# A change to a kernel

A Trainium2 kernel in raw Bass. Each change is traced through the code before it is run; then its result is given, and at the end why.

## The inputs

From the reference program:

~~~python
D_MODEL = 1024
BATCH = 1
SEQ = 128
DEPTH = 2
DEC_BATCH = 1
DEC_SEQ = 256
PAST_LEN = 128
GRID_W = 64
N_BRANCH = 4
BRANCH_W = D_MODEL // 4
POOL_GROUPS = 4
POOL_GC = BRANCH_W // POOL_GROUPS
POOL_WINDOWS = (2, 4, 8, 16)
DA_HEADS = 4
DA_HD = BRANCH_W // DA_HEADS
DA_D = DA_HD // 2
FT_GROUPS = 4
FT_GC = BRANCH_W // FT_GROUPS
MLA_HEADS = 4
MLA_NOPE = 64
MLA_ROPE = 32
MLA_V = 64
MLA_QK = MLA_NOPE + MLA_ROPE
Q_LORA = 192
KV_LORA = 128
FFN_HIDDEN = 2816
CONV_W = 3
ROPE_BASE = 10000.0
EPS = 1e-6
Q_BLOCK = 128
GATE_COLS = N_BRANCH * D_MODEL
POOL_COLS = BRANCH_W
DA_COLS = 3 * DA_HEADS * DA_HD
FT_COLS = BRANCH_W
MLA_COLS = Q_LORA + KV_LORA + MLA_ROPE
IN_COLS = GATE_COLS + POOL_COLS + DA_COLS + FT_COLS + MLA_COLS
IN_SPLITS = [GATE_COLS, GATE_COLS + POOL_COLS, GATE_COLS + POOL_COLS + DA_COLS,
             GATE_COLS + POOL_COLS + DA_COLS + FT_COLS]
kernel_name = 'hybrid_diffusion_prefix_trunk_step'
~~~

The reference program's inputs, by name, type and shape:

~~~text
x_prompt: float32 [1, 128, 1024]
x_sample: float32 [1, 256, 1024]
c: float32 [1, 1024]
c_ctx: float32 [1024]
cache_diff_k: float32 [1, 2, 128, 4, 64]
cache_diff_v: float32 [1, 2, 128, 4, 64]
cache_mla_ckv: float32 [1, 2, 128, 128]
cache_mla_krope: float32 [1, 2, 128, 32]
w_ada: float32 [2, 1024, 6144]
b_ada: float32 [2, 6144]
g_norm1: float32 [2, 1024]
g_norm2: float32 [2, 1024]
w_in: float32 [2, 1024, 5728]
pool_w: float32 [2, 4, 64, 64]
pool_scale: float32 [2, 256]
diff_qnorm: float32 [2, 32]
diff_knorm: float32 [2, 32]
diff_lambda: float32 [2, 4, 32]
diff_subln: float32 [2, 64]
mla_qa_norm: float32 [2, 192]
w_uq: float32 [2, 192, 384]
mla_kv_norm: float32 [2, 128]
w_ukv: float32 [2, 128, 512]
mla_qnorm: float32 [2, 96]
mla_knorm: float32 [2, 96]
w_branch: float32 [2, 4, 256, 1024]
w_out: float32 [2, 1024, 1024]
w_up: float32 [2, 1024, 5632]
conv_w: float32 [2, 3, 5632]
conv_b: float32 [2, 5632]
w_down: float32 [2, 2816, 1024]
~~~

## The kernel

This version passes the check below. Parts that the changes do not touch are left out, as marked.

~~~python
import math
from contextlib import ExitStack
import concourse.bass as bass
from concourse import mybir
F32 = mybir.dt.float32
F32R = mybir.dt.float32r
ACT = mybir.ActivationFunctionType
ALU = mybir.AluOpType
AX = mybir.AxisListType.X
P = 128
D = 1024
KD = D // P
DEPTH = 2
CTX, LAT, PAST = 128, 256, 128
GAP = 2
L0 = CTX + GAP
TOK = CTX + GAP + LAT
GRID_W = 64
HEADS = 4
HD = 64
DAD = 32
QKW = 96
NOPE, ROPE, VW = 64, 32, 64
QL, KVL = 192, 128
FFN = 2816
FB = FFN // P
EPS = 1e-6
WINDOWS = (2, 4, 8, 16)
UNIT = KD * P
SLOTS = 4
U_MIX, U_GATE, U_BR, U_OUT, U_UP, U_DN = 13, 32, 8, 8, 2 * FB, 3 * KD
G0 = U_MIX
B0 = G0 + U_GATE
# ... lines 34 to 36 left out
UNITS = D0 + U_DN
SLOT_USES = [len(range(s, UNITS, SLOTS)) for s in range(SLOTS)]
ADA = 48
HEAD, ADA_M, ADA_S, ADA_E = 16, 32, 40, 48
HEAD_PARTS = ((0, 4), (4, 8), (8, 12), (12, 14), (14, 16))
ADA_STEP = [1, 1, 2] * 4 + [0] + [1] * 11
ADA_TAIL = 3
STRIP = 32
PREP_GATES = 8
STEPS = 24
MIX = ["xa0", "xa1", "q0", "q1", "k0", "k1", "v0", "v1", "xc0", "xc1", "cq", "ckv", "cqr"]
PJ = {n: i for i, n in enumerate(("xa0", "xa1", "xc0", "xc1", "q0", "q1", "k0", "k1", "cq", "ckv", "cqr"))}
SPLIT_ORDER = (0, 1, 4, 5, 2, 3, 6, 7)
PCOL, _n = {}, 0
for _name, _w in (("g1", 8), ("g2", 8), ("b_ada", ADA), ("conv_w", 3 * 2 * FB), ("conv_b", 2 * FB),
                  ("pool_scale", 2), ("qn", 1), ("kn", 1), ("subln", 1), ("one_minus_init", 1),
                  ("lam_init", 1), ("lam", 4 * DAD), ("qa_a", 1), ("qa_b", 1), ("kvn", 1),
# ... lines 54 to 57 left out
PW = _n
CCOL = {n: (i * P, (i + 1) * P) for i, n in enumerate(("ones", "ident", "ones32", "ones64", "rot"))}
# ... lines 60 to 62 left out
CW = 11 * P
TP_C, TP_L = 0, 4 * CTX
TF_C = TP_L + 4 * 2 * LAT
TF_L = TF_C + 2 * CTX
TW = TF_L + 2 * 2 * LAT
HC = 2 * PAST + HEADS * HD + PAST + PAST
ACT_OWN, DVE_OWN = 19, 178
class Links:
    def __init__(self, eng, sem, per_layer):
        self.eng, self.sem, self.per, self.n = eng, sem, per_layer, 0
        self.layer, self.loop, self.step = 0, 0, 0
    def __call__(self, ins):
        self.n += 1
        return ins.then_inc(self.sem, 1)
    def wait(self):
        self.eng.wait_ge(self.sem, self.layer * self.per + self.loop * self.step + self.n)
    def begin(self, index, step):
        self.loop, self.step, self.start = index, step, self.n
    def end(self, times):
        assert self.n - self.start == self.step, (self.n - self.start)
        self.n += self.step * (times - 1)
        self.loop = self.step = 0
def program(nc, stream, ada_w, params, caches, consts, time_consts, x_in, cond,
            y_out, k_out, v_out, ckv_out, krope_out):
    ctx = ExitStack()
    with ctx:
        def tile(name, width, offset, dt=F32, parts=P):
            offset = -(-offset // 32) * 32
            return nc.alloc_sbuf_tensor_at(name, [parts, width], dt, offset=offset), offset + 4 * width
        def sem(name):
            return ctx.enter_context(nc.semaphore(name))
        def blocks(t, width=TOK):
            return t[:, :].rearrange("p (k t) -> p k t", t=width)
        o = nc.sbuf_base
# ... lines 97 to 111 left out
        par, o = tile("params", PW, o)
        cn, o = tile("consts", CW, o)
        ca, o = tile("cached", HC, o)
        wide_t, o = tile("wide", KD * TOK, o)
# ... lines 116 to 126 left out
        rs_t, o = tile("rstd", 4 * (TOK + PAST), o)
        z_t, o = tile("pool_z", 3 * 2 * P, o)
# ... lines 129 to 133 left out
        br_t, o = tile("branch", 8 * TOK, o)
# ... lines 135 to 145 left out
        brh_t, o = tile("branch_hi", 6 * TOK, att, F32R)
# ... lines 147 to 159 left out
        x, ahi, alo, wide = blocks(x_t), blocks(ahi_t), blocks(alo_t), blocks(wide_t)
        mhi, mlo, br, pj = blocks(mhi_t), blocks(mlo_t), blocks(br_t), blocks(pj_t)
        brl, brh = blocks(brl_t), blocks(brh_t)
# ... lines 163 to 172 left out
        branch_hi = [brh[:, SPLIT_ORDER.index(b)] if b < 6 else ahi[:, b] for b in range(8)]
        branch_bank = [[bank_of % 7 for bank_of in range(4 * d, 4 * d + 4)] for d in range(KD)]
# ... lines 175 to 177 left out
        rs = blocks(rs_t, TOK + PAST)
# ... lines 179 to 185 left out
        EPSC, NEGLAM, GSUB = small[:, 0:1], small[:, 1:2], small[:, 2:3]
        def pc(name, a=0, b=None, p0=0, p1=P):
            lo, hi = PCOL[name]
            return par[p0:p1, lo + a:(hi if b is None else lo + b)]
        def cc(name, p0=0, p1=P, a=0, b=None):
            lo, hi = CCOL[name]
            return cn[p0:p1, lo + a:(hi if b is None else lo + b)]
        bank = [ctx.enter_context(nc.psum_tensor(f"bank{i}", [P, 512], F32)) for i in range(8)]
        RANGES = ((0, CTX, 0), (L0, TOK, 1))
        TILES = (0, L0, L0 + P)
        raw_loaded = [sem(f"raw_loaded{s}") for s in range(SLOTS)]
        ada_loaded = [sem(f"ada_loaded{s}") for s in range(2)]
        head_loaded = [sem(f"head_loaded{n}") for n in range(len(HEAD_PARTS))]
        x_loaded = sem("x_loaded")
        cond_loaded, ones_loaded, consts_loaded, par_loaded = (
            sem(n) for n in ("cond_loaded", "ones_loaded", "consts_loaded", "par_loaded"))
        tc_loaded, stored, y_stored = sem("tc_loaded"), sem("stored"), sem("y_stored")
        hi_ready, lo_ready, unit_done, ada_done = sem("hi_ready"), sem("lo_ready"), sem("unit_done"), sem("ada_done")
        act_own, dve_own, pool_own = sem("act_own"), sem("dve_own"), sem("pool_own")
# ... lines 205 to 208 left out
        mix_out, gate_ready = sem("mix_out"), sem("gate_ready")
        lam_prod, lam_exp = sem("lam_prod_ready"), sem("lam_exp")
        psq, pss, prs = sem("prep_sq"), sem("prep_ss"), sem("prep_rstd")
        da_normed, ckv_normed, rot_done, da_roped = sem("da_normed"), sem("ckv_normed"), sem("rot_done"), sem("da_roped")
        uq_done, uq_out, uqsq, uqss, uqrs, uq_normed = (
            sem(n) for n in ("uq_done", "uq_out", "uq_sq", "uq_ss", "uq_rstd", "uq_normed"))
        uk_done, uk_out, kr_copied, uksq, ukss, ukrs, uk_normed = (
            sem(n) for n in ("uk_done", "uk_out", "kr_copied", "uk_sq", "uk_ss", "uk_rstd", "uk_normed"))
        vm_done, vm_out, mrot_done, mla_roped = sem("vm_done"), sem("vm_out"), sem("mrot_done"), sem("mla_roped")
        tm1_done, tm1_out, tm2_done, tm2_out = sem("tm1_done"), sem("tm1_out"), sem("tm2_done"), sem("tm2_out")
        scores_done, nm_ready, exp_done, probs_ready, turned, turned_out, av_done, av_out = (
            sem(n) for n in ("scores_done", "negmax_ready", "exp_done", "probs_ready", "turned", "turned_out",
                             "av_done", "av_out"))
        subsq, subss, subrs, sub_out = sem("sub_sq"), sem("sub_ss"), sem("sub_rstd"), sem("sub_out")
        br_hi, br_lo = sem("branch_hi"), sem("branch_lo")
        br_done, gated_ready, merged_ready, mrg_hi, mrg_lo = (
            sem(n) for n in ("branch_done", "gated_ready", "merged_ready", "merged_hi", "merged_lo"))
        x1_ready, x2_ready = sem("x1_ready"), sem("x2_ready")
        tap1, conv_g, conv_v, mlp_tanh, mlp_full, mlp_hi, mlp_lo = (
            sem(n) for n in ("tap1", "conv_gate", "conv_val", "mlp_tanh", "mlp_full", "mlp_hi", "mlp_lo"))
        FROM = 1
        block = ctx.enter_context(nc.Block())
        @block.sync
        def _(sp):
            def load_head(a, at):
                part = next(n for n, (a0, a1) in enumerate(HEAD_PARTS) if a0 <= a < a1)
                sp.dma_start(head[a], ada_w[at, :, :].rearrange("a p n -> (a p) n")).then_inc(head_loaded[part], 16)
            sp.dma_start(cond_t[:, :], cond).then_inc(cond_loaded, 16)
            sp.dma_start(cn[:, 0:P], consts[:, 0:P]).then_inc(ones_loaded, 16)
            for a in range(HEAD):
                if a == 4:
                    sp.dma_start(x_t[:, :], x_in).then_inc(x_loaded, 16)
                load_head(a, slice(a, a + 1))
            sp.dma_start(cn[:, P:CW], consts[:, P:CW]).then_inc(consts_loaded, 16)
            with sp.Fori(0, DEPTH) as l:
                def load_ada(a):
                    sp.wait_ge(ada_done, l * ADA + a - 1)
                    sp.dma_start(ada[a % 2][:, :], ada_w[bass.ds(l * (ADA - HEAD) + DEPTH * HEAD + a - HEAD, 1), :, :].rearrange("a p n -> (a p) n")
                                 ).then_inc(ada_loaded[a % 2], 16)
                def load_unit(u, i=0):
                    sp.wait_ge(unit_done, FROM + l * UNITS + i * SLOTS + max(u - SLOTS + 1, 0))
                    sp.dma_start(raw[u % SLOTS][:, :],
                                 stream[bass.ds(l * UNITS + i * SLOTS + u, 1), :, :].rearrange("a p n -> (a p) n")
                                 ).then_inc(raw_loaded[u % SLOTS], 16)
                load_unit(0)
                load_unit(1)
                sp.wait_ge(x2_ready, FROM + l * KD)
                sp.dma_start(par[:, :], params[bass.ds(l, 1), :, :].rearrange("a p n -> (a p) n")).then_inc(par_loaded, 16)
                sp.dma_start(ca[:, :], caches[bass.ds(l, 1), :, :].rearrange("a p n -> (a p) n")).then_inc(par_loaded, 16)
                load_unit(2)
                load_unit(3)
                sp.dma_start(tc[:, :], time_consts).then_inc(tc_loaded, 16)
                load_ada(HEAD)
                load_ada(HEAD + 1)
                first_step = G0 + PREP_GATES
# ... lines 264 to 268 left out
                        load_ada(a)
                    used += ADA_STEP[i]
                    load_unit(first_step + SLOTS + i)
                for a in range(used + 2, ADA_E):
                    load_ada(a)
                for u in range(first_step + SLOTS + STEPS, P0 + SLOTS):
                    load_unit(u)
                with sp.Fori(0, U_UP // SLOTS) as i:
                    for j in range(SLOTS):
                        load_unit(P0 + SLOTS + j, i)
                with sp.If(l < DEPTH - 1):
                    for n, u in enumerate(range(D0 + SLOTS, UNITS)):
                        load_unit(u)
                        if n == 1:
                            sp.wait_ge(mlp_lo, FROM + 1 + (l + 1) * FB)
                        if n == HEAD - 1:
                            sp.wait_ge(ada_done, (l + 1) * ADA)
                        if 1 <= n <= HEAD:
                            load_head(n - 1, bass.ds(l * HEAD + n - 1 + HEAD, 1))
# ... lines 288 to 290 left out
            for k0, k1 in ((0, 6), (6, 7), (7, 8)):
                sp.wait_ge(x2_ready, FROM + (DEPTH - 1) * KD + k1)
                sp.dma_start(y_out[:, k0 * TOK:k1 * TOK], x_t[:, k0 * TOK:k1 * TOK]).then_inc(y_stored, 16)
            sp.wait_ge(y_stored, 48)
            sp.wait_ge(stored, 16 * 4 * DEPTH)
        @block.gpsimd
        def _(pool):
# ... lines 298 to 322 left out
        def _(act):
            def A(out, in_, func, **kw):
                return nc.scalar.activation(out, in_, func, **kw)
            def logs():
                nc.scalar.preload_act_table_set("natural_log_exp_and_others")
            def tanhs():
                nc.scalar.preload_act_table_set("exp_and_others")
            tanhs()
            act.wait_ge(eps_ready, 1)
            act.wait_ge(cond_loaded, 16)
            A(condx, cond_t[:, :].rearrange("p (k c) -> p k c", c=2), ACT.Exp, scale=-1.0).then_inc(cond_exp, 1)
            def square(k):
                A(wide[:, k:k + 2, :], x[:, k:k + 2, :], ACT.Square).then_inc(sq_ready, 1)
            act.wait_ge(x_loaded, 16)
            for k in range(0, KD, 2):
                square(k)
            own = Links(act, act_own, ACT_OWN)
            with act.Fori(0, DEPTH) as l:
                own.layer = l
                own.n = 0
                def split(u, i=0):
                    s = u % SLOTS
                    act.wait_ge(raw_loaded[s], 16 * (l * SLOT_USES[s] + i + u // SLOTS + 1))
                    act.wait_ge(unit_done, FROM + l * UNITS + i * SLOTS + max(u - SLOTS + 1, 0))
                    A(whi[s][:, :], raw[s][:, :], ACT.Copy).then_inc(hi_ready, 1)
                def rstd(out, ss, width, exs, p1=P):
                    own(A(out, ss, ACT.Ln, scale=1.0 / width, bias=EPSC[0:p1]))
                    own.wait()
                    A(out, out, ACT.Exp, scale=-0.5).then_inc(exs, 1)
                def norm(n):
                    shift = mod[:, 0:8, :] if n == 0 else mod[:, 24:32, :]
                    act.wait_ge(ss_done, l * 2 + n + 1)
                    own(A(rsn, bank[4][:, 0:TOK], ACT.Ln, scale=1.0 / D, bias=EPSC))
                    own.wait()
                    A(rsn, rsn, ACT.Exp, scale=-0.5).then_inc(rstd_ready, 1)
                    tanhs()
                    if n == 0:
                        split(0)
                        split(1)
                    else:
                        split(P0 + 2)
                    for k in range(KD):
                        act.wait_ge(norm_full, (l * 2 + n) * KD + k + 1)
                        for a, e, c in RANGES:
                            ins = A(ahi[:, k, a:e], wide[:, k, a:e], ACT.Identity, bias=shift[:, k, c:c + 1])
                        ins.then_inc(norm_hi, 1)
# ... lines 369 to 372 left out
                for u in range(U_MIX):
                    split(u + 2)
                    act.wait_ge(unit_done, FROM + l * UNITS + u + 1)
                    name = MIX[u]
                    if name in PJ:
# ... lines 378 to 384 left out
                for i, (name, rows) in enumerate((("q0", P), ("q1", P), ("k0", P), ("k1", P), ("cq", P), ("cqr", NOPE), ("ckv", P))):
                    A(wide[0:rows, i, :], pj[0:rows, PJ[name], :], ACT.Square).then_inc(psq, 1)
                def gate(g):
                    u = G0 + g
                    act.wait_ge(unit_done, FROM + l * UNITS + u + 1)
                    A(gates[g], bank[u % 2][:, 0:TOK], ACT.Tanh, scale=0.5).then_inc(gate_ready, 1)
                logs()
                for i in range(6):
                    act.wait_ge(pss, l * 6 + i + 1)
                    out = rs_t[:, i * TOK:(i + 1) * TOK] if i < 5 else z_t[:, 0:TOK]
                    rstd(out, bank[2 + i][:, 0:TOK], (DAD, DAD, DAD, DAD, QL, KVL)[i], prs)
                    if i == 2:
                        split(G0 + 2)
                tanhs()
                gate(0)
                split(G0 + 3)
# ... lines 401 to 403 left out
                act.wait_ge(uq_out, (l + 1) * HEADS)
                A(wide[0:QKW, 0:4, :], qm[0:QKW, :, :], ACT.Square).then_inc(uqsq, 1)
                gate(1)
                split(G0 + 4)
                logs()
                for h in range(HEADS):
                    act.wait_ge(uqss, l * HEADS + h + 1)
                    rstd(rs[0:QKW, h, 0:TOK], bank[4 + h][0:QKW, 0:TOK], QKW, uqrs, QKW)
                tanhs()
                gate(2)
                split(G0 + 5)
# ... lines 415 to 417 left out
                act.wait_ge(kr_copied, (l + 1) * 2)
                A(wide[0:QKW, 0:4, :], km[0:QKW, :, :], ACT.Square).then_inc(uksq, 1)
                A(wide_t[0:QKW, 4 * TOK:4 * TOK + 512], kmp_t[0:QKW, :], ACT.Square).then_inc(uksq, 1)
                gate(3)
                split(G0 + 6)
                logs()
                act.wait_ge(uq_normed, (l + 1) * HEADS)
                for h in range(HEADS):
                    act.wait_ge(ukss, l * 5 + h + 1)
                    rstd(rs_t[0:QKW, h * TOK:(h + 1) * TOK], bank[4 + h][0:QKW, 0:TOK], QKW, ukrs, QKW)
                act.wait_ge(ukss, l * 5 + 5)
                rstd(rs_t[0:QKW, 4 * TOK:4 * TOK + 512], bank[2][0:QKW, :], QKW, ukrs, QKW)
                tanhs()
                act.wait_ge(vm_done, l * 2 + 2)
                A(vm[:, 2:4, :], bank[3][:, :].rearrange("p (t c) -> p t c", t=2), ACT.Copy).then_inc(vm_out, 1)
# ... lines 433 to 435 left out
                split(G0 + 8)
                act.wait_ge(prs, (l + 1) * 6)
                act.wait_ge(ckv_normed, l + 1)
                act.wait_ge(tm1_done, l * 5 + 1)
# ... lines 440 to 458 left out
                def turn_out(i):
                    act.wait_ge(turned, l * STEPS + i + 1)
                    act.wait_ge(av_done, FROM + l * STEPS + i)
                    n = P if (i // 4) % 3 == 0 else 3 * P
                    A(pt_t[:, 0:n], bank[4][:, 0:n], ACT.Copy).then_inc(turned_out, 1)
                def split_branch(n):
                    b = SPLIT_ORDER[n]
                    A(branch_hi[b], br[:, b, :], ACT.Copy).then_inc(br_hi, 1)
                for i in range(STEPS):
# ... lines 468 to 479 left out
                    n = P if (i // 4) % 3 == 0 else 3 * P
                    act.wait_ge(nm_ready, l * STEPS + i + 1)
                    c = 8 + 8 * (i % 2)
                    for m in range(maps):
                        ins = A(exps[:, i % 2, m, 0:n], bank[2 + m][:, 0:n], ACT.Exp,
                                scale=DAD ** -0.5 if i < 12 else QKW ** -0.5,
                                bias=small[:, c + 2 + m:c + 3 + m], accum_out=small[:, c + 4 + m:c + 5 + m])
                    ins.then_inc(exp_done, 1)
                    if i == 13:
                        logs()
                        for b in range(2):
                            act.wait_ge(subss, l * 2 + b + 1)
                            rstd(wide[:, 2 + b, :], bank[(6, 3)[b]][:, 0:TOK], HD, subrs)
                        tanhs()
                    gate(PREP_GATES + i)
                    if i == 12:
                        act.wait_ge(av_out, FROM + l * 6 + 3)
                        act.wait_ge(br_gap, l + 1)
                        A(wide[:, 0:2, :], br[:, 2:4, :], ACT.Square).then_inc(subsq, 1)
                turn_out(STEPS - 1)
                act.wait_ge(unit_done, FROM + l * UNITS + B0)
                act.wait_ge(av_out, FROM + (l + 1) * 6)
                split_branch(6)
                split_branch(7)
                for d in range(KD + 1):
                    if d < KD:
                        split(B0 + d + 2)
                    if d >= 1:
                        act.wait_ge(merged_ready, l * KD + d)
                        A(mhi[:, d - 1, :], msum[:, (d - 1) % 2, :], ACT.Copy, scale=0.5).then_inc(mrg_hi, 1)
                for d in range(KD):
                    split(O0 + d + 2)
# ... lines 512 to 548 left out
        def _(dve):
            V = nc.vector
# ... lines 551 to 565 left out
            with dve.Fori(0, DEPTH) as l:
                own.layer = l
                own.n = 0
                def split(u, i=0):
                    s = u % SLOTS
                    dve.wait_ge(hi_ready, l * UNITS + i * SLOTS + u + 1)
                    V.tensor_tensor(wlo[s][:, :], raw[s][:, :], whi[s][:, :].bitcast(F32), ALU.subtract).then_inc(lo_ready, 1)
                def low(out, full, high):
                    return V.tensor_tensor(out, full, high.bitcast(F32), ALU.subtract)
                def modulation(g, k0, k1, c0=0):
                    w = (k1 - k0) * STRIP
                    dve.wait_ge(ada_done, l * ADA + (HEAD, ADA_M, ADA_S, ADA_E)[g])
                    own.wait()
                    V.transpose(rt_t[:, 0:w], bank[7][:, c0:c0 + w]).then_inc(mod_read, 1)
                    dve.wait_ge(mod_read, FROM + 4 * l + g + 1)
                    own(V.tensor_tensor(mod[:, k0:k1, :], turned_mod[:, 0:k1 - k0, 0:2],
                                        pc("b_ada", k0, k1).unsqueeze(2).to_broadcast([P, k1 - k0, 2]), ALU.add))
                def scales(out, k0, gain):
                    own.wait()
                    own(V.scalar_tensor_tensor(out, mod[:, k0:k0 + KD, :], 1.0,
                                               pc(gain).unsqueeze(2).to_broadcast([P, KD, 2]), ALU.add, ALU.mult))
                def norm(n):
                    scale, shift = (sc1, mod[:, 0:8, :]) if n == 0 else (sc2, mod[:, 24:32, :])
                    if n == 0:
                        split(0)
                        split(1)
                        dve.wait_ge(par_loaded, 32 * l + 32)
                        modulation(0, 0, 16)
                        scales(sc1, 8, "g1")
                    for t in (ahi, alo):
                        own(V.memset(t[:, :, CTX:L0].bitcast(F32), 0.0))
                    own.wait()
                    dve.wait_ge(rstd_ready, l * 2 + n + 1)
                    for k in range(KD + 1):
                        if k < KD:
                            for a, b, c in RANGES:
                                ins = V.scalar_tensor_tensor(wide[:, k, a:b], x[:, k, a:b], scale[:, k, c:c + 1],
                                                             rsn[:, a:b], ALU.mult, ALU.mult)
                            ins.then_inc(norm_full, 1)
                        if k >= 1:
                            dve.wait_ge(norm_hi, (l * 2 + n) * KD + k)
                            for a, b, c in RANGES:
                                ins = V.scalar_tensor_tensor(alo[:, k - 1, a:b], wide[:, k - 1, a:b], shift[:, k - 1, c:c + 1],
                                                             ahi[:, k - 1, a:b].bitcast(F32), ALU.add, ALU.subtract)
                            ins.then_inc(norm_lo, 1)
                norm(0)
                V.memset(br[:, :, CTX:L0], 0.0).then_inc(br_gap, 1)
                lam = pc("lam").rearrange("p (a b d) -> p a b d", a=2, b=2)
                lp = lamp_t[:, :].rearrange("p (a d) -> p a d", a=2)
                own(V.tensor_tensor(lp, lam[:, :, 0, :], lam[:, :, 1, :], ALU.mult))
                own.wait()
                V.reduce_sum(small[:, 4:6], lp, AX).then_inc(lam_prod, 1)
                dve.wait_ge(lam_exp, l + 1)
                own(V.tensor_tensor(small[:, 1:2], small[:, 7:8], small[:, 6:7], ALU.subtract))
                own.wait()
                own(V.tensor_tensor(NEGLAM, NEGLAM, pc("lam_init"), ALU.subtract))
                own(V.tensor_tensor(GSUB, pc("subln"), pc("one_minus_init"), ALU.mult))
                for u in range(U_MIX):
                    split(u + 2)
                for i, (name, gain) in enumerate((("q0", "qn"), ("q1", "qn"), ("k0", "kn"), ("k1", "kn"))):
                    dve.wait_ge(prs, l * 6 + i + 1)
                    r = pj[:, PJ[name], :]
                    V.scalar_tensor_tensor(r, r, pc(gain), rs_t[:, i * TOK:(i + 1) * TOK], ALU.mult, ALU.mult).then_inc(da_normed, 1)
                dve.wait_ge(prs, l * 6 + 5)
                r = pj[:, PJ["cq"], :]
                own(V.scalar_tensor_tensor(r, r, pc("qa_a"), rs_t[:, 4 * TOK:5 * TOK], ALU.mult, ALU.mult))
                r = pj[0:NOPE, PJ["cqr"], :]
                own(V.scalar_tensor_tensor(r, r, pc("qa_b", p1=NOPE), rs_t[0:NOPE, 4 * TOK:5 * TOK], ALU.mult, ALU.mult))
                dve.wait_ge(prs, l * 6 + 6)
                own.wait()
                r = pj[:, PJ["ckv"], :]
# ... lines 637 to 692 left out
                def attention_out(i):
                    n, c0 = (2 if i < 12 else 6), TILES[(i // 4) % 3]
                    dve.wait_ge(av_done, FROM + l * STEPS + i + 1)
                    V.tensor_copy(br[:, n:n + 2, c0:c0 + P],
                                  bank[5][:, 0:2 * P].rearrange("p (b t) -> p b t", b=2)).then_inc(av_out, 1)
                def low_branch(n):
                    b = SPLIT_ORDER[n]
                    dve.wait_ge(br_hi, l * 8 + n + 1)
                    low(brl[:, b, :], br[:, b, :], branch_hi[b]).then_inc(br_lo, 1)
# ... lines 702 to 743 left out
                def merged_low(d):
                    dve.wait_ge(mrg_hi, l * KD + d + 1)
                    V.scalar_tensor_tensor(mlo[:, d, :], msum[:, d % 2, :], 0.5, mhi[:, d, :].bitcast(F32),
                                           ALU.mult, ALU.subtract).then_inc(mrg_lo, 1)
# ... lines 748 to 762 left out
                def residual(d, b, gate0, done):
                    for a, e, c in RANGES:
                        ins = V.scalar_tensor_tensor(x[:, d, a:e], bank[b][:, a:e], mod[:, gate0 + d, c:c + 1], x[:, d, a:e],
                                                     ALU.mult, ALU.add)
                    ins.then_inc(done, 1)
# ... lines 768 to 774 left out
                PAIR = 3
# ... lines 776 to 809 left out
        def _(pe):
            T = nc.tensor
            def modulate(w, a):
                if a < ADA_M:
                    n, c0, k, strips = 512, 0, a % 16 // 2, (2 * (a % 2), 2 * (a % 2) + 1)
                else:
                    n, c0, k, strips = 256, 256 * (a >= ADA_S), a % 8, range(4)
                for q, strip in enumerate(strips):
                    p0 = STRIP * strip
                    ins = T.matmul(bank[7][p0:p0 + STRIP, c0:c0 + n], conds[:, k, :], w[:, q * n:(q + 1) * n],
                                   start=k == 0, stop=k == KD - 1)
                ins.then_inc(ada_done, 1)
            pe.wait_ge(cond_ready, 1)
            pe.wait_ge(ones_loaded, 16)
            with pe.Fori(0, DEPTH) as l:
                def unit_ready(u, i=0):
                    pe.wait_ge(hi_ready, l * UNITS + i * SLOTS + u + 1)
                    pe.wait_ge(lo_ready, l * UNITS + i * SLOTS + u + 1)
                def dense(out, u, ws, hi, lo, first=True, last=True):
                    s = u % SLOTS
                    n = len(ws)
                    for k, w in enumerate(ws):
                        T.matmul(out, wb[s][0][:, w, :], hi[k], start=first and k == 0, stop=False)
                        T.matmul(out, wb[s][0][:, w, :], lo[k], start=False, stop=False)
                        ins = T.matmul(out, wb[s][1][:, w, :], hi[k], start=False, stop=last and k == n - 1)
                    return ins
                HI = [ahi[:, k, :] for k in range(KD)]
                LO = [alo[:, k, :] for k in range(KD)]
                def pair(u, b, hi, lo, wait):
                    unit_ready(u)
                    unit_ready(u + 1)
                    for k in range(KD):
                        wait(k)
                        for q in range(2):
                            ins = dense(bank[b + q][:, 0:TOK], u + q, [k], hi[k:k + 1], lo[k:k + 1], k == 0, k == KD - 1)
                            if k == KD - 1:
                                ins.then_inc(unit_done, 1)
                def ada_units(a0, a1):
                    for a in range(a0, a1):
                        pe.wait_ge(ada_loaded[a % 2], 16 * (l * ((ADA - HEAD) // 2) + (a - HEAD) // 2 + 1))
                        modulate(ada[a % 2], a)
                def square_sums(n):
                    for k in range(KD):
                        if k % 2 == 0:
                            pe.wait_ge(sq_ready, (l * 2 + n) * 4 + k // 2 + 1)
                        ins = T.matmul(bank[4][:, 0:TOK], cc("ones"), wide[:, k, :], start=k == 0, stop=k == KD - 1)
                    ins.then_inc(ss_done, 1)
# ... lines 857 to 880 left out
                def gate(g):
                    u = G0 + g
                    unit_ready(u)
                    if g < 2:
                        pe.wait_ge(mix_out, (l + 1) * U_MIX)
                    else:
                        pe.wait_ge(gate_ready, l * U_GATE + g - 1)
                    dense(bank[u % 2][:, 0:TOK], u, range(KD), HI, LO).then_inc(unit_done, 1)
# ... lines 889 to 926 left out
                def latent_values(t):
                    src = ca[:, 512:512 + PAST] if t == 3 else pj[:, PJ["ckv"], TILES[t]:TILES[t] + P]
                    return T.matmul(bank[3][:, (t % 2) * 256:(t % 2) * 256 + 256].rearrange("p (h c) -> p h c", h=HEADS),
                                    src, wk[:, :, NOPE:], start=True, stop=True)
# ... lines 931 to 935 left out
                for h in range(HEADS):
                    T.matmul(bank[4 + h][0:QKW, 0:TOK], cc("ones", 0, QKW, 0, QKW), wide[0:QKW, h, :],
                             start=True, stop=True).then_inc(ukss, 1)
                T.matmul(bank[2][0:QKW, :], cc("ones", 0, QKW, 0, QKW), wide_t[0:QKW, 4 * TOK:4 * TOK + 512],
                         start=True, stop=True).then_inc(ukss, 1)
                pe.wait_ge(vm_out, l * 2 + 1)
                latent_values(2)
                latent_values(3).then_inc(vm_done, 1)
                gate(4)
                pe.wait_ge(uk_normed, (l + 1) * 5)
                for i in range(4):
                    t, h = (qm, km)[i // 2], 2 * (i % 2)
                    T.matmul(bank[4 + i][NOPE:QKW, :].rearrange("p (b t) -> p b t", b=2), cc("rot", 0, QKW, NOPE, QKW),
                             t[0:QKW, h:h + 2, L0:TOK], start=True, stop=True).then_inc(mrot_done, 1)
                gate(5)
                pe.wait_ge(vm_out, (l + 1) * 2)
                pe.wait_ge(mla_roped, FROM + (l + 1) * 4)
                for t, c0 in enumerate(TILES):
# ... lines 954 to 1010 left out
                def turn(i):
                    pe.wait_ge(probs_ready, l * STEPS + i + 1)
                    pe.wait_ge(turned_out, FROM + l * STEPS + i)
                    n = 1 if (i // 4) % 3 == 0 else 3
                    for k in range(n):
                        ins = T.transpose(bank[4][:, k * P:(k + 1) * P], exps[:, i % 2, 0, k * P:(k + 1) * P], cc("ident"))
                    ins.then_inc(turned, 1)
                def weigh(i):
                    qt, h = (i // 4) % 3, i % 4
                    pe.wait_ge(turned_out, FROM + l * STEPS + i + 1)
                    if h == 0:
                        pe.wait_ge(av_out, FROM + l * 6 + i // 4)
                    out = bank[5][(h % 2) * HD:(h % 2) * HD + HD, (h // 2) * P:(h // 2) * P + P]
                    hs = slice(h * HD, (h + 1) * HD)
                    if i < 12:
                        vs = [val[:, 0, hs]] if qt == 0 else [val[:, 1, hs], val[:, 2, hs], ca[:, 256 + h * HD:256 + (h + 1) * HD]]
                    else:
                        vs = [vm[:, 0, hs]] if qt == 0 else [vm[:, 1, hs], vm[:, 2, hs], vm[:, 3, hs]]
                    for k, v in enumerate(vs):
                        ins = T.matmul(out, v, pt[:, k, :], start=k == 0, stop=k == len(vs) - 1)
                    ins.then_inc(av_done, 1)
                for i in range(STEPS):
# ... lines 1033 to 1035 left out
                    if i == 13:
                        pe.wait_ge(subsq, l + 1)
                        for b in range(2):
                            T.matmul(bank[(6, 3)[b]][:, 0:TOK], cc("ones64"), wide[:, b, :], start=True, stop=True).then_inc(subss, 1)
                    gate(PREP_GATES + i)
                    if i >= 1:
                        weigh(i - 1)
                    if i == 13:
                        pe.wait_ge(mod_read, FROM + 4 * l + 2)
                    ada_units(HEAD + sum(ADA_STEP[:i]), HEAD + sum(ADA_STEP[:i + 1]))
                turn(STEPS - 1)
                ada_units(HEAD + sum(ADA_STEP), HEAD + sum(ADA_STEP) + ADA_TAIL)
                weigh(STEPS - 1)
                for d in range(KD):
                    unit_ready(B0 + d)
                    for n in range(4):
                        use = 4 * d + n
                        if use >= 7:
                            pe.wait_ge(gated_ready, FROM + l * KD * 4 + use - 6)
                        else:
                            sem_, count = ((gate_ready, (l + 1) * U_GATE), (gate_ready, (l + 1) * U_GATE),
                                           (exp_done, (l + 1) * STEPS), (exp_done, (l + 1) * STEPS),
                                           (turned_out, FROM + (l + 1) * STEPS), (av_out, FROM + (l + 1) * 6),
                                           (subrs, (l + 1) * 2))[use]
                            pe.wait_ge(sem_, count)
                        pe.wait_ge(br_lo, l * 8 + (2, 6, 4, 8)[n])
                        ins = dense(bank[branch_bank[d][n]][:, 0:TOK], B0 + d, (2 * n, 2 * n + 1),
                                    branch_hi[2 * n:2 * n + 2], [brl[:, 2 * n, :], brl[:, 2 * n + 1, :]])
                        ins.then_inc(br_done if n < 3 else unit_done, 1)
                MH = [mhi[:, k, :] for k in range(KD)]
                ML = [mlo[:, k, :] for k in range(KD)]
                pair(O0, 0, MH, ML, lambda k: pe.wait_ge(mrg_lo, l * KD + k + 1))
                for d in range(2, KD):
                    unit_ready(O0 + d)
                    if d >= SLOTS:
                        pe.wait_ge(x1_ready, FROM + l * KD + d - SLOTS + 1)
                    dense(bank[d % 4][:, 0:TOK], O0 + d, range(KD), MH, ML).then_inc(unit_done, 1)
                square_sums(1)
                ada_units(HEAD + sum(ADA_STEP) + ADA_TAIL, ADA_E)
                pair(P0, 0, HI, LO, lambda k: pe.wait_ge(norm_lo, (l * 2 + 1) * KD + k + 1))
                for j in range(2, SLOTS):
                    unit_ready(P0 + j)
                    dense(bank[j][:, 0:TOK], P0 + j, range(KD), HI, LO).then_inc(unit_done, 1)
                with pe.Fori(0, U_UP // SLOTS - 1) as i:
                    for j in range(SLOTS):
                        unit_ready(P0 + SLOTS + j, i)
                        pe.wait_ge((conv_g, conv_v)[j % 2], FROM + l * FB + i * 2 + 2 + j // 2)
                        dense(bank[j][:, 0:TOK], P0 + j, range(KD), HI, LO).then_inc(unit_done, 1)
                with pe.Fori(0, 2) as i:
                    for d in range(4):
# ... lines 1086 to 1094 left out
def _constants():
    import numpy as np
    f = np.float32
    cn = np.zeros((P, CW), f)
    def put(name, a):
        cn[:a.shape[0], CCOL[name][0]:CCOL[name][0] + a.shape[1]] = a
# ... lines 1101 to 1114 left out
    for name, fn in (("cos", np.cos), ("sin", np.sin)):
        rows = fn((t // GRID_W).astype(f)[None, :] * inv[:, None])
        cols = fn((t % GRID_W).astype(f)[None, :] * inv[:, None])
        put(name, np.tile(np.concatenate([rows, rows, cols, cols]), (4, 1)))
# ... lines 1119 to 1135 left out
def kernel(**inputs):
# ... lines 1137 to 1141 left out
    def units(a, n):
        k = a.shape[0] // P
        return a.reshape(k, P, n, P).transpose(2, 1, 0, 3).reshape(n, P, k * P)
    stream = np.zeros((DEPTH * UNITS, P, UNIT), f)
    ada = np.zeros((DEPTH * ADA, P, UNIT), f)
    par = np.zeros((DEPTH, P, PW), f)
    cache = np.zeros((DEPTH, P, HC), f)
    for l in range(DEPTH):
# ... lines 1150 to 1168 left out
        own = DEPTH * HEAD + l * (ADA - HEAD)
# ... lines 1170 to 1173 left out
        def put(name, a):
            a = np.asarray(a)
            par[l, :a.shape[0], PCOL[name][0]:PCOL[name][0] + a.shape[1]] = a
# ... lines 1177 to 1182 left out
        put("qn", np.tile(w["diff_qnorm"][l], 4)[:, None])
        put("kn", np.tile(w["diff_knorm"][l], 4)[:, None])
        put("subln", np.tile(w["diff_subln"][l], 2)[:, None])
# ... lines 1186 to 1209 left out
    cn, tc = _constants()
    arrays = {"stream": stream, "ada_w": ada, "params": par, "caches": cache, "consts": cn, "time_consts": tc,
              "x_in": x_in.reshape(P, KD * TOK), "cond": np.ascontiguousarray(cond)}
    outs = {"y_out": (P, KD * TOK), "k_out": (DEPTH, P, 2 * CTX), "v_out": (DEPTH, CTX, 256),
            "ckv_out": (DEPTH, KVL, CTX), "krope_out": (DEPTH, ROPE, CTX)}
    nc = bacc.Bacc("TRN2", target_bir_lowering=False, num_devices=1)
    args = {k: nc.dram_tensor(k, v.shape, F32, kind="ExternalInput").ap() for k, v in arrays.items()}
    args |= {k: nc.dram_tensor(k, v, F32, kind="ExternalOutput").ap() for k, v in outs.items()}
# ... lines 1218 to 1228 left out
~~~

## The check

Each version is built for the chip and then run in the instruction-level simulator with its race detector on. The run must end, and the outputs must be finite and agree with the reference within bounds. A version can fail by a data race, a semaphore race, a deadlock, NaN or inf, wrong values, a read of memory that it has not written, or a refusal by the build. The simulator fills memory that was never written with NaN and refuses most reads of bytes that still belong to an earlier tile.

## Change 1, to the kernel above

~~~diff
--- before.py
+++ after.py
@@ -40,13 +40,14 @@
 HEAD, ADA_M, ADA_S, ADA_E = 16, 32, 40, 48
 HEAD_PARTS = ((0, 4), (4, 8), (8, 12), (12, 14), (14, 16))
 ADA_STEP = [1, 1, 2] * 4 + [0] + [1] * 11
-ADA_TAIL = 3
+ADA_TAIL = 1
 STRIP = 32
 PREP_GATES = 8
 STEPS = 24
 MIX = ["xa0", "xa1", "q0", "q1", "k0", "k1", "v0", "v1", "xc0", "xc1", "cq", "ckv", "cqr"]
 PJ = {n: i for i, n in enumerate(("xa0", "xa1", "xc0", "xc1", "q0", "q1", "k0", "k1", "cq", "ckv", "cqr"))}
 SPLIT_ORDER = (0, 1, 4, 5, 2, 3, 6, 7)
+HEAD_PARAMS = 8 + 8 + ADA
 PCOL, _n = {}, 0
 for _name, _w in (("g1", 8), ("g2", 8), ("b_ada", ADA), ("conv_w", 3 * 2 * FB), ("conv_b", 2 * FB),
                   ("pool_scale", 2), ("qn", 1), ("kn", 1), ("subln", 1), ("one_minus_init", 1),
@@ -74,8 +75,8 @@
     def __call__(self, ins):
         self.n += 1
         return ins.then_inc(self.sem, 1)
-    def wait(self):
-        self.eng.wait_ge(self.sem, self.layer * self.per + self.loop * self.step + self.n)
+    def wait(self, but=0):
+        self.eng.wait_ge(self.sem, self.layer * self.per + self.loop * self.step + self.n - but)
     def begin(self, index, step):
         self.loop, self.step, self.start = index, step, self.n
     def end(self, times):
@@ -197,8 +198,9 @@
         ada_loaded = [sem(f"ada_loaded{s}") for s in range(2)]
         head_loaded = [sem(f"head_loaded{n}") for n in range(len(HEAD_PARTS))]
         x_loaded = sem("x_loaded")
-        cond_loaded, ones_loaded, consts_loaded, par_loaded = (
-            sem(n) for n in ("cond_loaded", "ones_loaded", "consts_loaded", "par_loaded"))
+        cond_loaded, ones_loaded, consts_loaded, head_par_loaded, par_loaded = (
+            sem(n) for n in ("cond_loaded", "ones_loaded", "consts_loaded", "head_par_loaded",
+                           "par_loaded"))
         tc_loaded, stored, y_stored = sem("tc_loaded"), sem("stored"), sem("y_stored")
         hi_ready, lo_ready, unit_done, ada_done = sem("hi_ready"), sem("lo_ready"), sem("unit_done"), sem("ada_done")
         act_own, dve_own, pool_own = sem("act_own"), sem("dve_own"), sem("pool_own")
@@ -239,7 +241,6 @@
                 if a == 4:
                     sp.dma_start(x_t[:, :], x_in).then_inc(x_loaded, 16)
                 load_head(a, slice(a, a + 1))
-            sp.dma_start(cn[:, P:CW], consts[:, P:CW]).then_inc(consts_loaded, 16)
             with sp.Fori(0, DEPTH) as l:
                 def load_ada(a):
                     sp.wait_ge(ada_done, l * ADA + a - 1)
@@ -250,13 +251,18 @@
                     sp.dma_start(raw[u % SLOTS][:, :],
                                  stream[bass.ds(l * UNITS + i * SLOTS + u, 1), :, :].rearrange("a p n -> (a p) n")
                                  ).then_inc(raw_loaded[u % SLOTS], 16)
+                def load_params(c0, c1, done):
+                    sp.dma_start(par[:, c0:c1], params[bass.ds(l, 1), :, c0:c1].rearrange("a p n -> (a p) n")).then_inc(done, 16)
+                sp.wait_ge(x2_ready, FROM + l * KD)
+                load_params(0, HEAD_PARAMS, head_par_loaded)
                 load_unit(0)
                 load_unit(1)
-                sp.wait_ge(x2_ready, FROM + l * KD)
-                sp.dma_start(par[:, :], params[bass.ds(l, 1), :, :].rearrange("a p n -> (a p) n")).then_inc(par_loaded, 16)
-                sp.dma_start(ca[:, :], caches[bass.ds(l, 1), :, :].rearrange("a p n -> (a p) n")).then_inc(par_loaded, 16)
+                load_params(HEAD_PARAMS, PW, par_loaded)
                 load_unit(2)
                 load_unit(3)
+                sp.dma_start(ca[:, :], caches[bass.ds(l, 1), :, :].rearrange("a p n -> (a p) n")).then_inc(par_loaded, 16)
+                with sp.If(l < 1):
+                    sp.dma_start(cn[:, P:CW], consts[:, P:CW]).then_inc(consts_loaded, 16)
                 sp.dma_start(tc[:, :], time_consts).then_inc(tc_loaded, 16)
                 load_ada(HEAD)
                 load_ada(HEAD + 1)
@@ -345,10 +351,18 @@
                     act.wait_ge(raw_loaded[s], 16 * (l * SLOT_USES[s] + i + u // SLOTS + 1))
                     act.wait_ge(unit_done, FROM + l * UNITS + i * SLOTS + max(u - SLOTS + 1, 0))
                     A(whi[s][:, :], raw[s][:, :], ACT.Copy).then_inc(hi_ready, 1)
-                def rstd(out, ss, width, exs, p1=P):
-                    own(A(out, ss, ACT.Ln, scale=1.0 / width, bias=EPSC[0:p1]))
-                    own.wait()
-                    A(out, out, ACT.Exp, scale=-0.5).then_inc(exs, 1)
+                def rstds(items, after={}):
+                    for i in range(len(items) + 1):
+                        if i < len(items):
+                            out, ss, width, ready, (semaphore, count) = items[i]
+                            act.wait_ge(semaphore, count)
+                            own(A(out, ss, ACT.Ln, scale=1.0 / width, bias=EPSC[0:out.shape[0]]))
+                        if i >= 1:
+                            out, ready = items[i - 1][0], items[i - 1][3]
+                            own.wait(1 if i < len(items) else 0)
+                            A(out, out, ACT.Exp, scale=-0.5).then_inc(ready, 1)
+                        if i in after:
+                            after[i]()
                 def norm(n):
                     shift = mod[:, 0:8, :] if n == 0 else mod[:, 24:32, :]
                     act.wait_ge(ss_done, l * 2 + n + 1)
@@ -389,12 +403,9 @@
                     act.wait_ge(unit_done, FROM + l * UNITS + u + 1)
                     A(gates[g], bank[u % 2][:, 0:TOK], ACT.Tanh, scale=0.5).then_inc(gate_ready, 1)
                 logs()
-                for i in range(6):
-                    act.wait_ge(pss, l * 6 + i + 1)
-                    out = rs_t[:, i * TOK:(i + 1) * TOK] if i < 5 else z_t[:, 0:TOK]
-                    rstd(out, bank[2 + i][:, 0:TOK], (DAD, DAD, DAD, DAD, QL, KVL)[i], prs)
-                    if i == 2:
-                        split(G0 + 2)
+                outs = [rs_t[:, i * TOK:(i + 1) * TOK] for i in range(5)] + [z_t[:, 0:TOK]]
+                rstds([(outs[i], bank[2 + i][:, 0:TOK], (DAD, DAD, DAD, DAD, QL, KVL)[i], prs, (pss, l * 6 + i + 1))
+                       for i in range(6)], {2: lambda: split(G0 + 2)})
                 tanhs()
                 gate(0)
                 split(G0 + 3)
@@ -406,9 +417,8 @@
                 gate(1)
                 split(G0 + 4)
                 logs()
-                for h in range(HEADS):
-                    act.wait_ge(uqss, l * HEADS + h + 1)
-                    rstd(rs[0:QKW, h, 0:TOK], bank[4 + h][0:QKW, 0:TOK], QKW, uqrs, QKW)
+                rstds([(rs[0:QKW, h, 0:TOK], bank[4 + h][0:QKW, 0:TOK], QKW, uqrs, (uqss, l * HEADS + h + 1))
+                       for h in range(HEADS)])
                 tanhs()
                 gate(2)
                 split(G0 + 5)
@@ -422,11 +432,9 @@
                 split(G0 + 6)
                 logs()
                 act.wait_ge(uq_normed, (l + 1) * HEADS)
-                for h in range(HEADS):
-                    act.wait_ge(ukss, l * 5 + h + 1)
-                    rstd(rs_t[0:QKW, h * TOK:(h + 1) * TOK], bank[4 + h][0:QKW, 0:TOK], QKW, ukrs, QKW)
-                act.wait_ge(ukss, l * 5 + 5)
-                rstd(rs_t[0:QKW, 4 * TOK:4 * TOK + 512], bank[2][0:QKW, :], QKW, ukrs, QKW)
+                rstds([(rs_t[0:QKW, h * TOK:(h + 1) * TOK], bank[4 + h][0:QKW, 0:TOK], QKW, ukrs, (ukss, l * 5 + h + 1))
+                       for h in range(HEADS)]
+                      + [(rs_t[0:QKW, 4 * TOK:4 * TOK + 512], bank[2][0:QKW, :], QKW, ukrs, (ukss, l * 5 + 5))])
                 tanhs()
                 act.wait_ge(vm_done, l * 2 + 2)
                 A(vm[:, 2:4, :], bank[3][:, :].rearrange("p (t c) -> p t c", t=2), ACT.Copy).then_inc(vm_out, 1)
@@ -487,9 +495,8 @@
                     ins.then_inc(exp_done, 1)
                     if i == 13:
                         logs()
-                        for b in range(2):
-                            act.wait_ge(subss, l * 2 + b + 1)
-                            rstd(wide[:, 2 + b, :], bank[(6, 3)[b]][:, 0:TOK], HD, subrs)
+                        rstds([(wide[:, 2 + b, :], bank[(6, 3)[b]][:, 0:TOK], HD, subrs, (subss, l * 2 + b + 1))
+                               for b in range(2)])
                         tanhs()
                     gate(PREP_GATES + i)
                     if i == 12:
@@ -589,7 +596,7 @@
                     if n == 0:
                         split(0)
                         split(1)
-                        dve.wait_ge(par_loaded, 32 * l + 32)
+                        dve.wait_ge(head_par_loaded, 16 * l + 16)
                         modulation(0, 0, 16)
                         scales(sc1, 8, "g1")
                     for t in (ahi, alo):
@@ -612,6 +619,7 @@
                 V.memset(br[:, :, CTX:L0], 0.0).then_inc(br_gap, 1)
                 lam = pc("lam").rearrange("p (a b d) -> p a b d", a=2, b=2)
                 lp = lamp_t[:, :].rearrange("p (a d) -> p a d", a=2)
+                dve.wait_ge(par_loaded, 32 * l + 32)
                 own(V.tensor_tensor(lp, lam[:, :, 0, :], lam[:, :, 1, :], ALU.mult))
                 own.wait()
                 V.reduce_sum(small[:, 4:6], lp, AX).then_inc(lam_prod, 1)
@@ -942,12 +950,12 @@
                 latent_values(2)
                 latent_values(3).then_inc(vm_done, 1)
                 gate(4)
+                gate(5)
                 pe.wait_ge(uk_normed, (l + 1) * 5)
                 for i in range(4):
                     t, h = (qm, km)[i // 2], 2 * (i % 2)
                     T.matmul(bank[4 + i][NOPE:QKW, :].rearrange("p (b t) -> p b t", b=2), cc("rot", 0, QKW, NOPE, QKW),
                              t[0:QKW, h:h + 2, L0:TOK], start=True, stop=True).then_inc(mrot_done, 1)
-                gate(5)
                 pe.wait_ge(vm_out, (l + 1) * 2)
                 pe.wait_ge(mla_roped, FROM + (l + 1) * 4)
                 for t, c0 in enumerate(TILES):
@@ -1043,25 +1051,31 @@
                     if i == 13:
                         pe.wait_ge(mod_read, FROM + 4 * l + 2)
                     ada_units(HEAD + sum(ADA_STEP[:i]), HEAD + sum(ADA_STEP[:i + 1]))
+                ada_units(HEAD + sum(ADA_STEP), HEAD + sum(ADA_STEP) + ADA_TAIL)
                 turn(STEPS - 1)
-                ada_units(HEAD + sum(ADA_STEP), HEAD + sum(ADA_STEP) + ADA_TAIL)
+                def branch(d, n):
+                    use = 4 * d + n
+                    if use >= 7:
+                        pe.wait_ge(gated_ready, FROM + l * KD * 4 + use - 6)
+                    else:
+                        semaphore, count = ((gate_ready, (l + 1) * U_GATE), (gate_ready, (l + 1) * U_GATE),
+                                            (exp_done, (l + 1) * STEPS), (exp_done, (l + 1) * STEPS),
+                                            (turned_out, FROM + (l + 1) * STEPS), (av_out, FROM + (l + 1) * 6),
+                                            (subrs, (l + 1) * 2))[use]
+                        pe.wait_ge(semaphore, count)
+                    pe.wait_ge(br_lo, l * 8 + (2, 6, 4, 8)[n])
+                    ins = dense(bank[branch_bank[d][n]][:, 0:TOK], B0 + d, (2 * n, 2 * n + 1),
+                                branch_hi[2 * n:2 * n + 2], [brl[:, 2 * n, :], brl[:, 2 * n + 1, :]])
+                    ins.then_inc(br_done if n < 3 else unit_done, 1)
+                unit_ready(B0)
+                for n in range(3):
+                    branch(0, n)
                 weigh(STEPS - 1)
-                for d in range(KD):
+                branch(0, 3)
+                for d in range(1, KD):
                     unit_ready(B0 + d)
                     for n in range(4):
-                        use = 4 * d + n
-                        if use >= 7:
-                            pe.wait_ge(gated_ready, FROM + l * KD * 4 + use - 6)
-                        else:
-                            sem_, count = ((gate_ready, (l + 1) * U_GATE), (gate_ready, (l + 1) * U_GATE),
-                                           (exp_done, (l + 1) * STEPS), (exp_done, (l + 1) * STEPS),
-                                           (turned_out, FROM + (l + 1) * STEPS), (av_out, FROM + (l + 1) * 6),
-                                           (subrs, (l + 1) * 2))[use]
-                            pe.wait_ge(sem_, count)
-                        pe.wait_ge(br_lo, l * 8 + (2, 6, 4, 8)[n])
-                        ins = dense(bank[branch_bank[d][n]][:, 0:TOK], B0 + d, (2 * n, 2 * n + 1),
-                                    branch_hi[2 * n:2 * n + 2], [brl[:, 2 * n, :], brl[:, 2 * n + 1, :]])
-                        ins.then_inc(br_done if n < 3 else unit_done, 1)
+                        branch(d, n)
                 MH = [mhi[:, k, :] for k in range(KD)]
                 ML = [mlo[:, k, :] for k in range(KD)]
                 pair(O0, 0, MH, ML, lambda k: pe.wait_ge(mrg_lo, l * KD + k + 1))
~~~

### Trace

1. The hunks in order.
   - `ADA_TAIL` goes 3 → 1. `HEAD_PARAMS` is new, 8+8+48 = 64 columns.
   - `Links.wait` gets `but`.
   - A new semaphore `head_par_loaded` is created.
   - SP: the `cn[:, P:CW]` load moves into the loop under `If(l < 1)`. `par` is loaded in two column parts. The `ca` load moves after unit 3. Units 0 and 1 now follow the `x2_ready` wait.
   - ACT: `rstd` becomes `rstds`, with Ln of item i issued before Exp of item i-1, at four sites (rs_t, z_t, wide; banks 2-7).
   - DVE: `norm(0)` waits `head_par_loaded`, and `par_loaded` is waited before the lam product.
   - PE: `gate(5)` moves ahead of the `uk_normed` wait and the rot matmuls.
   - PE: the tail `ada_units` moves before `turn(STEPS - 1)`. `branch(0, 0..2)` moves before `weigh(STEPS - 1)`.

2. Does the parameter split cover its readers? g1, g2 and b_ada come first in PCOL, at columns 0..64, exactly the head part. `modulation(0, 0, 16)` and `scales(sc1, 8, "g1")` read only those, behind `head_par_loaded` 16l+16. `par_loaded` still gets two DMAs per layer, the rest of `par` and `ca`, so 32l+32 is their full count. The lam, qn and qa_a readers on DVE come after that wait. Hidden readers on Pool cannot be judged here.

3. Can the late `cn` load hang? Before it SP waits `x2_ready` ≥ 1 + 0 and `unit_done` ≥ 1 for units 0..3 (max(u-3, 0) = 0). Those are the FROM seeds, whose lines are left out. No printed PE work is needed, so the load is issued early. The consumers' `consts_loaded` waits are left out too.

4. Does `own.wait(1 ...)` guard Exp(i-1)? With items 0..5, Ln0 makes n = a+1. At i=1, Ln1 makes n = a+2 and the wait asks for a+1, which is Ln0's completion; ACT is strict FIFO. In the middle, i=3: Ln3 makes a+4, the wait asks a+3, Exp2 follows. At i=6 there is no Ln, `but` is 0 and the wait asks a+6. Per layer the links are 2 + 6 + 4 + 5 + 2 = 19 = `ACT_OWN`. The bias slice `EPSC[0:out.shape[0]]` gives 96 or 128 rows, as before.

5. Could Ln(i)'s semaphore depend on Exp(i-1)? For ukss the four matmuls into banks 4..7 and the one into bank 2 are printed in a row with no `ukrs` wait between. For subss the two matmuls into banks 6 and 3 are likewise adjacent. The pss and uqss producers are left out, so they stay undecided on the printed lines.

6. `gate(5)` moved up: it waits hi and lo of unit 18 and `gate_ready` ≥ 32l + 4, the reads of gates 0..3. Bank is 18 % 2 = 0, last read by gate 3. ACT does `gate(3)` before the uk rstds and `split(G0+5)` earlier still, so neither needs mrot. DVE's split of unit 18 lies in lines 637-692, left out.

7. Now the ada stream. `sum(ADA_STEP)` = 16 + 0 + 11 = 27. PE in the steps does ada units 16..42, so `ada_done` in layer 0 is 16 (head) + 27 = 43. The tail formerly did 43, 44, 45 and took it to 46. With `ADA_TAIL = 1` it does only 43 and takes it to 44. The remaining 44..47 come at `ada_units(HEAD + sum(ADA_STEP) + ADA_TAIL, ADA_E)`, after `square_sums(1)`. In bank 7 the group of units 40..47 starts at a=40 and `branch_bank` is modulo 7, so nothing overwrites it meanwhile. The PSUM side is sound.

8. Who else was tuned to the count 46? SP after the steps does `for a in range(used + 2, ADA_E): load_ada(a)`, and only after it `for u in range(first_step + SLOTS + STEPS, P0 + SLOTS): load_unit(u)`. The start value of `used` is in lines 264-268, but it is pinned: units 16 and 17 are preloaded, the increments are `ADA_STEP[i]`, and every ada unit must be loaded once for the `ada_loaded` counts, so it starts at HEAD = 16 and ends at 43. The range is then 45, 46, 47.

9. Run it for l = 0. `load_ada(a)` waits `ada_done` ≥ a - 1.
   - a=45: ≥ 44, met after the shortened tail.
   - a=46: ≥ 45, which needs unit 44 modulated. PE does unit 44 only after `square_sums(1)`.
   - a=47: ≥ 46, met by the old tail of three, not now.
   SP therefore stands at a=46 with units from first_step + 4 + 24 = 21 + 28 = 49 not loaded. B0 = 13 + 32 = 45, so unit 49 is B0+4.

10. Can PE reach `square_sums(1)` without unit 49? `for d in range(1, KD)` calls `unit_ready(B0 + d)`. At d=4 it waits `hi_ready` and `lo_ready` ≥ 50. ACT's split of unit 49 waits `raw_loaded[1]` for that load, which SP has not issued. PE stops there. The later pair at O0, the dense units, `square_sums(1)` and ada unit 44 all come behind it in the same queue. SP waits for `ada_done` 45, PE for unit 49: a closed cycle. No other printed place increments `ada_done`; the head's modulations are already in the 16, and the next layer's are behind this point.

11. Is the cycle reached, or does the branch reorder stop things earlier? `branch(0, 0..2)` wait `br_lo` 2, 6, 4, `gate_ready` 32 and `exp_done` 24. Split branches 2 and 3 are entries 4 and 5 of `SPLIT_ORDER`, diff attention output that weighs 0..11 finished; only entries 6 and 7 need `weigh(23)`. Those waits do not need the last weigh, though the ACT lines 468-479 that place the early splits are left out. Bank 2 for n=2 is free after the last Exp, and `turn(23)` is already issued. Nothing printed fails before d=4.

12. Weighing. The shortened tail leaves `ada_done` at 44 while SP's in-order queue demands 45 before it loads branch unit B0+4, and this holds on every schedule in layer 0. The rest (parameter split, rstds, gate 5) closes or rests on unseen lines and is at most possible. The forecast is a hang, in the branch projection of the first layer.

Verdict before the run: it deadlocks (chance of passing: 4 in 100).

### Result

The version deadlocked.

~~~text
DeadlockException: Deadlock detected!
simulate(): machine quiescent with 7 timeline(s) still parked — deadlock:
  Core 0: ACT waits for SP, SP waits for PE, PE waits for ACT.
  The program has branches, so an instruction said to be still to come may never run.
  Core 0: ACT is stuck at I-2608 (RegisterAlu, just before kernel.py:331): raw_loaded1 (Sem101) is 192 and must be >= 208. SP I-154 (DMACopy, kernel.py:251) adds 16 on each pass of its loop, and SP is stuck in that loop at I-8290; 26 more instructions would add to it.
  Core 0: SP is stuck at I-8290 (FusedRegOps, just before kernel.py:247): ada_done (Sem123) is 44 and must be >= 45. PE I-4676 (Matmult, kernel.py:827) adds 1 on each pass of its loop, and PE is stuck in that loop at I-7082; 47 more instructions would add to it.
  Core 0: PE is stuck at I-7082 (EventSemaphore, just before kernel.py:840): hi_ready (Sem120) is 49 and must be >= 50. ACT I-1717 (Activation, kernel.py:331) adds 1 on each pass of its loop, and ACT is stuck in that loop at I-2608; 88 more instructions would add to it.
  Core 0: DVE is stuck at I-4109 (TensorTensor, kernel.py:579): hi_ready (Sem120) is 49 and must be >= 50. ACT I-1717 (Activation, kernel.py:331) adds 1 on each pass of its loop, and ACT is stuck in that loop at I-2608; 88 more instructions would add to it.
  Core 0: PL is stuck at I-1610 (EventSemaphore, just before kernel.py:324): gated_ready (Sem185) is 13 and must be >= 17. DVE I-4049 (TensorScalarPtr, kernel.py:764) adds 1 on each pass of its loop, and DVE is stuck in that loop at I-4109; 31 more instructions would add to it.
~~~

## Trying a fix

Steps 8 to 10 found it: SP stands at `ada_done` 44, wanting 45 for ada unit 46; PE and DVE want `hi_ready` 50 for unit 49; ACT wants `raw_loaded1` 208. The repair must take unit 49's load out from behind that wait, keeping `ADA_TAIL = 1`.

~~~diff
--- before.py
+++ after.py
@@ -276,8 +276,8 @@
                     used += ADA_STEP[i]
                     load_unit(first_step + SLOTS + i)
+                for u in range(first_step + SLOTS + STEPS, P0 + SLOTS):
+                    load_unit(u)
                 for a in range(used + 2, ADA_E):
                     load_ada(a)
-                for u in range(first_step + SLOTS + STEPS, P0 + SLOTS):
-                    load_unit(u)
                 with sp.Fori(0, U_UP // SLOTS) as i:
                     for j in range(SLOTS):
~~~

Units 49 to P0+3 now wait only `unit_done`, at most FROM + P0 in layer 0, which PE reaches before `square_sums(1)`. Ada 45 then needs count 44; ada 46 and 47 need 45 and 46, given by units 44 and 45. `pair(P0)` has its units loaded already. Load counts and slot guards stay the same. The remaining risk is a fault hidden after unit 49, such as the reordered branches or the second layer's parameter loads; a pass is likely. Chance of passing: 86 in 100.

The patched version passed the check.

The run confirms that the cycle is gone and that parameter split, `rstds` and branch order pass with it; no run tested those hunks alone, and the patched version was not run on a chip. The patch cures the fault with no wait loosened and `ADA_TAIL = 1` kept. It adds one ordering: ada 45, loadable at `ada_done` 44, now also stands behind units 49 to P0+3. The try rests on left-out lines 34 to 36 for `P0`, which it takes to be the unit right after the eight output units. No other printed place needs mending.

## Why change 1 failed

The rule is from the code: each engine's waits stand in its own program order, so a load behind an unmet wait is held even if its own wait is met. Before the change the tail of three took `ada_done` to 46 ahead of the branch units, which met the waits of ada 46 and 47. The Trainium skill's page "Debugging Trainium Hangs" names an unsatisfiable set of semaphore waits as a cause, so a chip would be expected to hang as well.

The trace in hindsight. The forecast was right, and steps 9 and 10 decided it. Step 8 inferred the unseen start of `used` as 16; the run's stop at ada unit 46 fits that. The unseen producers in steps 5 and 6 and the early splits in step 11 did not stop the run sooner, and the patched version, which differs from the failing one only in the load order, supports that they are harmless.

To carry over. When a constant moves work later on the consuming engine, recompute the counts that the loading engine's in-order queue waits for, and check that no load stands behind a wait that is met only by work which itself needs that load.
